# Mixing stage of each layer reworked: group softmax statistics, broadcast of the combination weights, and order and buffers of the gates and branch projections

A Trainium2 kernel in Tile, reviewed for correctness before it was run.

## The reference

~~~python
import jax, jax.numpy as jnp
from jax import lax
import numpy as np
D_MODEL = 1024
BATCH = 1
SEQ = 512
DEPTH = 2
HEAD_DIM = 64
DIL_PAIRS = ((128, 1), (512, 4), (2048, 16))
N_DIL_GROUPS = len(DIL_PAIRS)
DIL_HEADS_PER_GROUP = 4
DIL_HEADS = N_DIL_GROUPS * DIL_HEADS_PER_GROUP
SB_HEADS = 4
DIL_WIDTH = DIL_HEADS * HEAD_DIM
SB_WIDTH = SB_HEADS * HEAD_DIM
DIL_OUT_WIDTH = DIL_HEADS_PER_GROUP * HEAD_DIM
N_BRANCHES = 2
IN_COLS = 3 * DIL_WIDTH + 3 * SB_WIDTH + N_BRANCHES * D_MODEL
D_FF = 2816
CONV_WIDTH = 3
ROPE_THETA = 500000.0
ROPE_DIM = HEAD_DIM // 4
Q_BLOCK = 128
NORM_EPS = 1e-5
MAX_POS_OFFSET = 4096
MASK_VALUE = -1e30
kernel_name = "hybrid_dilated_stickbreaking_convffn"
def rms_norm(x, gain):
    xf = x.astype(jnp.float32)
    xf = xf * lax.rsqrt(jnp.mean(xf * xf, axis=-1, keepdims=True) + NORM_EPS)
    return (xf * gain.astype(jnp.float32)).astype(x.dtype)
def rope_tables(positions, dtype):
    inv_freq = ROPE_THETA ** (-jnp.arange(0, ROPE_DIM, 2, dtype=jnp.float32) / ROPE_DIM)
    ang = positions.astype(jnp.float32)[..., None] * inv_freq
    return (jnp.cos(ang)[:, :, None, None, :].astype(dtype),
            jnp.sin(ang)[:, :, None, None, :].astype(dtype))
def apply_partial_rope(x, cos, sin):
    half = ROPE_DIM // 2
    x1, x2, rest = x[..., :half], x[..., half:ROPE_DIM], x[..., ROPE_DIM:]
    return jnp.concatenate([x1 * cos - x2 * sin, x2 * cos + x1 * sin, rest], axis=-1)
def dilated_attention(q, k, v):
    b, s = q.shape[0], q.shape[1]
    n_blocks = s // Q_BLOCK
    scale = HEAD_DIM ** -0.5
    qs = [q[:, :, g] for g in range(N_DIL_GROUPS)]
    ks = [k[:, :, g] for g in range(N_DIL_GROUPS)]
    vs = [v[:, :, g] for g in range(N_DIL_GROUPS)]
    def block(t0):
        t = t0 + jnp.arange(Q_BLOCK)
        outs, lses = [], []
        for g, (window, dil) in enumerate(DIL_PAIRS):
            n_keys = window // dil + 1
            idx = t[:, None] - dil * jnp.arange(n_keys)[None, :]
            valid = idx >= 0
            idx = jnp.maximum(idx, 0)
            qg = lax.dynamic_slice_in_dim(qs[g], t0, Q_BLOCK, axis=1)
            kg = ks[g][:, idx]
            vg = vs[g][:, idx]
            sc = jnp.einsum('bqhd,bqkhd->bhqk', qg, kg).astype(jnp.float32) * scale
            sc = jnp.where(valid[None, None], sc, MASK_VALUE)
            m = jnp.max(sc, axis=-1, keepdims=True)
            p = jnp.exp(sc - m)
            den = jnp.sum(p, axis=-1)
            o = jnp.einsum('bhqk,bqkhd->bqhd', p, vg.astype(jnp.float32))
            o = o / jnp.transpose(den, (0, 2, 1))[..., None]
            outs.append(o)
            lses.append(m[..., 0] + jnp.log(den))
        o_all = jnp.stack(outs, axis=0)
        w = jax.nn.softmax(jnp.stack(lses, axis=0), axis=0)
        w = jnp.transpose(w, (0, 1, 3, 2))[..., None]
        return jnp.sum(w * o_all, axis=0).astype(q.dtype)
    out = lax.map(block, jnp.arange(n_blocks) * Q_BLOCK)
    return jnp.moveaxis(out, 0, 1).reshape(b, s, DIL_OUT_WIDTH)
def stick_breaking_attention(q, k, v):
    b, s = q.shape[0], q.shape[1]
    n_blocks = s // Q_BLOCK
    scale = HEAD_DIM ** -0.5
    key_pos = jnp.arange(s)
    def block(t0):
        qb = lax.dynamic_slice_in_dim(q, t0, Q_BLOCK, axis=1)
        z = jnp.einsum('bqhd,bkhd->bhqk', qb, k).astype(jnp.float32) * scale
        t = t0 + jnp.arange(Q_BLOCK)
        causal = key_pos[None, :] < t[:, None]
        log_keep = jnp.where(causal, jax.nn.log_sigmoid(-z), 0.0)
        suffix = lax.cumsum(log_keep, axis=3, reverse=True) - log_keep
        attn = jnp.where(causal, jnp.exp(jax.nn.log_sigmoid(z) + suffix), 0.0)
        return jnp.einsum('bhqk,bkhd->bqhd', attn, v.astype(jnp.float32)).astype(q.dtype)
    out = lax.map(block, jnp.arange(n_blocks) * Q_BLOCK)
    return jnp.moveaxis(out, 0, 1).reshape(b, s, SB_WIDTH)
def conv_ffn(h, w_up, conv_w, conv_b, w_down):
    up = h @ w_up
    a, bval = up[..., :D_FF], up[..., D_FF:]
    a = lax.conv_general_dilated(a, conv_w[:, None, :].astype(a.dtype), window_strides=(1,),
                                 padding=((CONV_WIDTH - 1, 0),),
                                 dimension_numbers=('NWC', 'WIO', 'NWC'),
                                 feature_group_count=D_FF) + conv_b
    return (jax.nn.silu(a) * bval) @ w_down
def setup_inputs(seed: int = 0) -> dict:
    key = jax.random.key(seed)
    ks = jax.random.split(key, 16)
    f32 = jnp.float32
    nrm = lambda k, shape, s: jax.random.normal(k, shape, f32) * s
    x = jax.random.normal(ks[0], (BATCH, SEQ, D_MODEL), f32)
    offset = jax.random.randint(ks[1], (BATCH, 1), 0, MAX_POS_OFFSET, dtype=jnp.int32)
    positions = offset + jnp.arange(SEQ, dtype=jnp.int32)[None, :]
    return {
        "x": x,
        "positions": positions,
        "norm_mix": 1.0 + nrm(ks[2], (DEPTH, D_MODEL), 0.05),
        "w_in": nrm(ks[3], (DEPTH, D_MODEL, IN_COLS), D_MODEL ** -0.5),
        "b_gate": nrm(ks[4], (DEPTH, N_BRANCHES * D_MODEL), 0.1),
        "w_proj_a": nrm(ks[5], (DEPTH, DIL_OUT_WIDTH, D_MODEL), DIL_OUT_WIDTH ** -0.5),
        "w_proj_b": nrm(ks[6], (DEPTH, SB_WIDTH, D_MODEL), SB_WIDTH ** -0.5),
        "w_out": nrm(ks[7], (DEPTH, D_MODEL, D_MODEL), D_MODEL ** -0.5),
        "norm_ffn": 1.0 + nrm(ks[8], (DEPTH, D_MODEL), 0.05),
        "w_up": nrm(ks[9], (DEPTH, D_MODEL, 2 * D_FF), D_MODEL ** -0.5),
        "conv_w": nrm(ks[10], (DEPTH, CONV_WIDTH, D_FF), CONV_WIDTH ** -0.5),
        "conv_b": nrm(ks[11], (DEPTH, D_FF), 0.02),
        "w_down": nrm(ks[12], (DEPTH, D_FF, D_MODEL), D_FF ** -0.5),
        "norm_final": 1.0 + nrm(ks[13], (D_MODEL,), 0.05),
    }
def reference(x, positions, norm_mix, w_in, b_gate, w_proj_a, w_proj_b, w_out,
              norm_ffn, w_up, conv_w, conv_b, w_down, norm_final):
    b, s, _ = x.shape
    cos, sin = rope_tables(positions, x.dtype)
    splits = np.cumsum([DIL_WIDTH, DIL_WIDTH, DIL_WIDTH, SB_WIDTH, SB_WIDTH, SB_WIDTH]).tolist()
    for l in range(DEPTH):
        h = rms_norm(x, norm_mix[l])
        proj = h @ w_in[l]
        dq, dk, dv, sq, sk, sv, gate_logits = jnp.split(proj, splits, axis=-1)
        dshape = (b, s, N_DIL_GROUPS, DIL_HEADS_PER_GROUP, HEAD_DIM)
        dq = apply_partial_rope(dq.reshape(dshape), cos, sin)
        dk = apply_partial_rope(dk.reshape(dshape), cos, sin)
        dv = dv.reshape(dshape)
        sshape = (b, s, SB_HEADS, HEAD_DIM)
        y_a = dilated_attention(dq, dk, dv) @ w_proj_a[l]
        y_b = stick_breaking_attention(sq.reshape(sshape), sk.reshape(sshape), sv.reshape(sshape)) @ w_proj_b[l]
        gates = jax.nn.sigmoid(gate_logits + b_gate[l])
        mixed = gates[..., :D_MODEL] * y_a + gates[..., D_MODEL:] * y_b
        x = x + mixed @ w_out[l]
        h = rms_norm(x, norm_ffn[l])
        x = x + conv_ffn(h, w_up[l], conv_w[l], conv_b[l], w_down[l])
    return rms_norm(x, norm_final)
_drawn_inputs = setup_inputs
def setup_inputs(seed=0):
    import zlib
    import numpy as np
    out = dict(_drawn_inputs(seed))
    spreads = {}
    factors = {'b_gate': 2.758, 'conv_b': 4.159}
    for name, (base, spread) in spreads.items():
        noise = np.random.default_rng([zlib.crc32(name.encode()), seed]).standard_normal(out[name].shape)
        drawn = base * np.exp(spread * noise) if base else spread * noise
        out[name] = __import__('jax').numpy.asarray(drawn.astype(out[name].dtype))
    for name, factor in factors.items():
        out[name] = (out[name] * factor).astype(out[name].dtype)
    return out
~~~

## The kernel before

This version passed the check below.

~~~python
import math
from contextlib import ExitStack, nullcontext
import numpy as np
import concourse.bass as bass
import concourse.tile as tile
from concourse import mybir
from concourse._compat import with_exitstack
F32 = mybir.dt.float32
F32R = mybir.dt.float32r
BF16 = mybir.dt.bfloat16
I32 = mybir.dt.int32
AF = mybir.ActivationFunctionType
ALU = mybir.AluOpType
AX = mybir.AxisListType
PSUM = bass.MemoryType.PSUM
L = 2
T = 512
D = 1024
KD = 8
FF = 2816
MF = 22
EPS = 1e-5
NEG = -1e30
GROUPS = (4, 4, 4, 4, 3, 3)
ND = 4
V_PAIRS = ((11, 6), (7, 8))
NRING = 12
NG = 12
NVT = 8
NB = 32
NRAW = 5
H = (slice(0, 256), slice(256, 512))
LNEXP = "natural_log_exp_and_others"
MIX_ORDER = (("gate", 0), ("gate", 1), ("gate", 2), ("p", 0), ("gate", 3), ("p", 1), ("p", 2), ("p", 3))
CONVS = {0: (0, 1, 2, 3), 1: (4, 5)}
RB_K = 5
SS_M, RB_M = 1, 7
NV = 120
MAGIC = 12582912.0
PI_LO = 3.1415925
C_ID, C_M0, C_M2, C_TRI, C_STR, C_INV, C_SGN = 0, 128, 384, 512, 640, 768, 769
C_N = 770
SHUF = [i + 8 if i % 16 < 8 else i - 8 for i in range(32)]
def ffn_order():
    out, prev, g0 = [], None, 0
    for n in GROUPS:
        for i in range(n):
            out.append(("up", g0, n, g0 + i))
            if prev:
                out += [("dn", *prev, c) for c in range(4 * i // n, 4 * (i + 1) // n)]
        prev, g0 = (g0, n), g0 + n
    return out + [("dn", *prev, c) for c in range(2)]
def weight_plan():
    plan = []
    c256 = lambda c: [(256 * c, 256 * c + 256)]
    v = [("in", range(KD), c256(a) + c256(b)) for a, b in V_PAIRS]
    plan.append(v[0])
    for c in (9, 10):
        plan.append(("in", range(KD), c256(c)))
    plan.append(v[1])
    for c in (0, 3, 1, 4, 2, 5):
        plan.append(("in", range(KD), c256(c)))
    for what, mp in MIX_ORDER:
        if what == "gate":
            plan.append(("in", range(KD), c256(12 + mp)))
            plan.append(("in", range(KD), c256(16 + mp)))
        else:
            plan.append(("p", range(4), c256(mp)))
    for c in range(4):
        plan.append(("out", range(KD), c256(c)))
    for what, g0, n, c in ffn_order():
        if what == "up":
            plan.append(("up", range(KD), [(128 * c, 128 * c + 128), (FF + 128 * c, FF + 128 * c + 128)]))
        elif g0 + n < MF:
            plan.append(("dn", range(g0, g0 + n), c256(c)))
        else:
            plan.append(("dn", range(g0, g0 + n), [(512 * c, 512 * c + 512)]))
    return plan
def plan_cols(p):
    return len(p[1]) * sum(b - a for a, b in p[2])
def shape_constants():
    c = np.zeros((128, C_N), np.float32)
    p = np.arange(128)[:, None]
    f = np.arange(128)[None, :]
    c[:, C_ID:C_ID + 128] = p == f
    c[:, C_M0:C_M0 + 128] = np.where(f >= p, 0.0, NEG)
    c[:, C_M0 + 128:C_M0 + 256] = np.where(f <= p, 0.0, NEG)
    c[:, C_M2:C_M2 + 128] = np.where((f <= p) & (p % 4 == f % 4), 0.0, NEG)
    c[:, C_TRI:C_TRI + 128] = np.where(p >= f, -1.0, 0.0)
    c[:, C_STR:C_STR + 128] = np.where(p < f, 0.0, NEG)
    inv = [float.fromhex(h) for h in ("0x1.0p+0", "0x1.8d275ep-3", "0x1.34119p-5", "0x1.ddee9cp-8",
                                      "0x1.72ba44p-10", "0x1.1f91fp-12", "0x1.be2188p-15", "0x1.5a0f4ep-17")]
    for r in range(128):
        c[r, C_INV] = inv[r % 8]
        c[r, C_SGN] = -1.0 if r % 16 < 8 else 1.0
    return c
@with_exitstack
def trunk(ctx: ExitStack, tc: tile.TileContext, xt_d, pos_d, cst_d, vec_d, w_d, out_d):
    nc = tc.nc
    V, S, G, PE = nc.vector, nc.scalar, nc.gpsimd, nc.tensor
    one = ctx.enter_context(tc.tile_pool(name="one", bufs=1))
    wp = ctx.enter_context(tc.tile_pool(name="wp", bufs=3))
    sp = ctx.enter_context(tc.tile_pool(name="sp", bufs=1))
    tp = ctx.enter_context(tc.tile_pool(name="tp", bufs=2))
    dp = ctx.enter_context(tc.tile_pool(name="dp", bufs=1, space=bass.MemoryType.DRAM))
    pa = ctx.enter_context(tc.tile_pool(name="pa", bufs=4, space=PSUM))
    pt = ctx.enter_context(tc.tile_pool(name="pt", bufs=4, space=PSUM))
    cnt = [0]
    def nm(s):
        cnt[0] += 1
        return f"{s}_{cnt[0]}"
    def slot(name, dt=F32):
        return sp.tile([128, 512], dt, tag="g", name=nm(name), bufs=NG)
    def vslot(name, dt=F32):
        return sp.tile([128, 512], dt, tag="v", name=nm(name), bufs=NVT)
    def vslot_r(name):
        return vslot(name, F32R)
    def bslot(name, dt=F32):
        return sp.tile([128, 512], dt, tag="b", name=nm(name), bufs=NB)
    def bslot_r(name):
        return bslot(name, F32R)
    def scratch(name, dt=F32):
        return temp(name, dt, bufs=4, tag="S")
    def temp(name, dt=F32, bufs=None, shape=(128, 512), tag=None):
        return tp.tile(list(shape), dt, tag=tag or name, name=nm(name), bufs=bufs)
    def acc():
        return pa.tile([128, 512], F32, tag="acc", name=nm("acc"))
    def att(name):
        return pt.tile([128, 512], F32, tag="att", name=nm(name))
    cst = one.tile([128, C_N], F32, name="cst")
    vec = one.tile([128, L * NV + 8], F32, name="vec")
    nc.scalar.dma_start(vec, vec_d)
    pre = S.preload_act_table_set(LNEXP)
    x_dram = dp.tile([128, KD, T], F32, name="x_dram")
    def x_tiles():
        return [sp.tile([128, 2, T], F32, tag="x", name=nm("x"), bufs=4) for _ in range(4)]
    xp = x_tiles()
    x = [xp[k // 2][:, k % 2] for k in range(KD)]
    nc.sync.dma_start(xp[0][:, 0], xt_d[:, 0])
    ident = cst[:, C_ID:C_ID + 128]
    ones = one.tile([128, 128], F32, name="ones")
    V.memset(ones, 1.0)
    eps_t = one.tile([128, 1], F32, name="eps_t")
    V.memset(eps_t, EPS)
    half_pi = one.tile([128, 1], F32, name="half_pi")
    V.memset(half_pi, math.pi / 2)
    Ct = one.tile([128, T], F32, name="Ct")
    St = one.tile([128, T], F32, name="St")
    def rope_tables(after):
        pf = temp("pf", tag="s1")
        V.tensor_copy(pf[0:1], pos[0:1])
        ps = att("pos")
        PE.matmul(ps, ones[0:1], pf[0:1], start=True, stop=True)
        ang = temp("t1", tag="s1")
        V.tensor_scalar(ang, ps, cst[:, C_INV:C_INV + 1], None, op0=ALU.mult)
        kf = temp("t2", tag="ss")
        V.tensor_scalar(kf, ang, 1.0 / (2 * math.pi), MAGIC, op0=ALU.mult, op1=ALU.add)
        V.tensor_scalar(kf, kf, -MAGIC, None, op0=ALU.add)
        c1 = 6.28125
        c2 = float(np.float32(np.round((2 * math.pi - c1) * 2.0 ** 20) / 2.0 ** 20))
        c3 = 2 * math.pi - c1 - c2
        for c in (c1, c2, c3):
            V.scalar_tensor_tensor(ang, kf, -c, ang, op0=ALU.mult, op1=ALU.add)
        V.tensor_scalar(ang, ang, PI_LO, -PI_LO, op0=ALU.min, op1=ALU.max)
        ab = temp("t3", tag="ss")
        with tc.issue_after(after):
            S.activation(ab, ang, AF.Abs)
        S.activation(St, ang, AF.Sin)
        last = S.activation(Ct, ab, AF.Sin, bias=half_pi, scale=-1.0)
        V.tensor_scalar(St, St, cst[:, C_SGN:C_SGN + 1], None, op0=ALU.mult)
        return preload(last)
    def nat(ap):
        return ap.rearrange("p (i r) -> p r i", r=4)
    def per(ap):
        return ap.rearrange("p (r i) -> p r i", r=4)
    def norm_split(k, gcol, st):
        h, lo = bslot_r("xh"), bslot_r("xl")
        g = vec[:, gcol + k:gcol + k + 1]
        S.activation(h, x[k], AF.Copy, scale=g)
        V.scalar_tensor_tensor(lo, x[k], g, h.bitcast(F32), op0=ALU.mult, op1=ALU.subtract)
        st["x", k] = (h, lo)
    def slot_r(name):
        return slot(name, F32R)
    def sq_sum(k, st):
        a = st.setdefault("a", [])
        if k < 2:
            a.append(scratch("sqa"))
            S.activation(a[k], x[k], AF.Square)
        else:
            q = temp("sq", tag="ta")
            S.activation(q, x[k], AF.Square)
            (V if k % 2 else G).tensor_tensor(a[k % 2], a[k % 2], q, ALU.add)
    def preload(after):
        with tc.issue_after(after.ins):
            return S.preload_act_table_set(LNEXP)
    last_nv = [None]
    def r_cols(sums, n, pre):
        ps = att("ss")
        for i, a in enumerate(sums):
            for c in range(n):
                PE.matmul(ps[:, c:c + 1], a[:, 128 * c:128 * c + 128], ones[:, 0:1], start=i + c == 0,
                          stop=i == len(sums) - 1, skip_group_check=True)
        v, y, t = (temp(w, shape=(128, 8))[:, :n] for w in ("nv", "ny", "nt"))
        last_nv[0] = V.tensor_scalar(v, ps[:, :n], 1.0 / D, EPS, op0=ALU.mult, op1=ALU.add)
        with tc.issue_after(pre.ins):
            S.activation(y, v, AF.Ln)
        S.activation(y, y, AF.Exp, scale=-0.5)
        V.scalar_tensor_tensor(t, y, -0.5, v, op0=ALU.mult, op1=ALU.mult)
        V.tensor_tensor(t, t, y, ALU.mult)
        V.scalar_tensor_tensor(y, t, 1.5, y, op0=ALU.add, op1=ALU.mult)
        return y
    last_row = [None]
    last_b = []
    def r_rows(y, n):
        rp = att("rb")
        for b in range(n):
            last_row[0] = PE.transpose(rp[:, 128 * b:128 * b + 128], y[:, b:b + 1].to_broadcast([128, 128]), ident)
        return rp
    def rsq(st, pre):
        y = r_cols(st["a"], 4, pre)
        r = one.tile([128, T], F32, tag="rbc", name=nm("rbc"), bufs=1)
        rbc = S.activation(r, r_rows(y, 4), AF.Copy)
        return r, y, rbc
    wpos = [0]
    plan = weight_plan()
    offs = np.cumsum([0] + [plan_cols(p) for p in plan])
    def wraw(what, between=None):
        l, i = divmod(wpos[0], len(plan))
        wpos[0] += 1
        assert plan[i][0] == what
        n, out = plan_cols(plan[i]), []
        for c in range(0, n, 1024):
            e = min(n, c + 1024)
            raw = wp.tile([128, 1024], F32, tag="raw", name=nm("raw"), bufs=NRAW)
            o = int(offs[i]) + c
            if between and c == 0:
                nc.sync.dma_start(raw[:, :512], w_d[l, :, o:o + 512])
                between(0)
                nc.sync.dma_start(raw[:, 512:], w_d[l, :, o + 512:o + 1024])
            else:
                nc.sync.dma_start(raw[:, :e - c], w_d[l, :, o:o + e - c])
            if between:
                between(c // 1024 + 1)
            out += [raw[:, a:min(a + 512, e - c)] for a in range(0, e - c, 512)]
        return out, len(plan[i][1])
    def wsplit(src, n=512):
        hi = wp.tile([128, 512], F32R, tag="w", name=nm("hi"), bufs=NRING)
        lo = wp.tile([128, 512], F32R, tag="w", name=nm("lo"), bufs=NRING)
        S.activation(hi[:, :n], src, AF.Copy)
        V.tensor_tensor(lo[:, :n], src, hi[:, :n].bitcast(F32), ALU.subtract)
        return hi, lo
    def wchunk(what, raw=None):
        raw, nk = raw or wraw(what)
        parts = [wsplit(a, a.shape[1]) for a in raw]
        def get(m, k):
            i = m * nk + k
            return [t[:, i % 4 * 128:i % 4 * 128 + 128] for t in parts[i // 4]]
        return get
    def proj(ps, w, xs, m, k0=0, cols=slice(0, T), after=None):
        n = len(xs)
        ps = ps[:, cols]
        for k in range(n):
            h, lo = xs[k][0][:, cols], xs[k][1][:, cols]
            a, b = w(m, k0 + k)
            with tc.issue_after(after[0]) if after and k >= after[1] else nullcontext():
                PE.matmul(ps, a, h, start=k == 0, stop=False)
                PE.matmul(ps, a, lo, start=False, stop=False)
                last = PE.matmul(ps, b, h, start=False, stop=k == n - 1)
        return last
    def split(src, mk, name):
        h, lo = mk(name + "h"), mk(name + "l")
        S.activation(h, src, AF.Copy)
        V.tensor_tensor(lo, src, h.bitcast(F32), ALU.subtract)
        return h, lo
    def vproj(raw, xs, rt, evict):
        ps = [acc() for _ in range(4)]
        for k in range(KD):
            hi, lo = wsplit(raw[k])
            ops = [(b, x, w) for x, w in ((0, hi), (1, hi), (0, lo)) for b in range(4)]
            if k == KD - 1:
                ops.sort(key=lambda o: o[0])
            for i, (b, x, w) in enumerate(ops):
                PE.matmul(ps[b], xs[k][x][:, 128 * b:128 * b + 128], w, start=k == 0 and x == 0 and w is hi,
                          stop=k == KD - 1 and w is lo)
        for b in range(4):
            S.activation(evict(b), ps[b], AF.Copy, scale=rt[:, b:b + 1])
    def by_residue(src, b, dst):
        for r in range(4):
            (nc.sync if r % 2 else nc.scalar).dma_start(dst[r][32 * b:32 * b + 32], src[r::4])
    def rope(q, k, perm):
        v = nat if perm else lambda a: a
        p = per if perm else lambda a: a
        parts = [(16 * (4 * a + 2 * i + j), o[i][64 * j:64 * j + 16]) for a, o in enumerate((q, k)) for i in range(2)
                 for j in range(2)]
        o, t = temp("rot", bufs=1), temp("rott", bufs=1)
        for c, src in parts:
            nc.sync.dma_start(o[c:c + 16], src)
        V.stream_shuffle(t, o, SHUF)
        V.tensor_tensor(p(t), p(t), v(St), ALU.mult)
        V.tensor_tensor(p(o), p(o), v(Ct), ALU.mult)
        V.tensor_tensor(o, o, t, ALU.add)
        for c, dst in parts:
            nc.sync.dma_start(dst, o[c:c + 16])
    def b_ops(hk, BT, eng=G):
        def pair(n, k, src, dst, c):
            hi, lo = dst[0][:, c], dst[1][:, c]
            S.activation(hi, src, AF.Copy)
            last_b.append(V.tensor_tensor(lo, src, hi.bitcast(F32), ALU.subtract))
            if n:
                BT[n, k] = hi, lo
        def plain(k):
            t = bslot_r("Bh"), bslot_r("Bl")
            pair(None, k, hs[k], t, slice(0, T))
            for j in range(2):
                BT[f"{1 + k // 4}{j + 1}", k % 4] = [a[:, H[j]] for a in t]
        tu = [temp("T", tag="s1") for _ in range(2)]
        hs = []
        for k in range(KD):
            hs.append(hk(k))
            if k < 4:
                if k % 2 == 0:
                    t = bslot_r("Bh"), bslot_r("Bl")
                pair("11", k, hs[k][:, H[0]], t, H[k % 2])
        q = {(i, j, k): hs[4 * i + k][:, H[j]] for i in range(2) for j in range(2) for k in range(4)}
        yield
        for n, d, a, b in (("1", (0, 0), (0, 1), (0, 0)), ("2", None, (1, 1), (0, 0)), ("3", (0, 1), (1, 1), (0, 1)),
                           ("4", None, (1, 0), None)):
            if n == "4":
                for k in range(4, KD):
                    plain(k)
            for k in range(4):
                if k % 2 == 0:
                    t = bslot_r("Bh"), bslot_r("Bl")
                t2 = tu[k // 2][:, H[k % 2]]
                o = q[(*d, k)] if d else t2
                eng.tensor_tensor(o, q[(*a, k)], q[(*b, k)] if b else t2, ALU.subtract)
                pair(n, k, o, t, H[k % 2])
            if n in ("2", "3"):
                yield
        yield
    def sprod(ps, w, BT, n, start):
        a, b = w
        for k in range(4):
            hi, lo = BT[n, k]
            c = slice(128 * k, 128 * k + 128)
            PE.matmul(ps, a[:, c], hi, start=start and k == 0, stop=False, skip_group_check=True)
            PE.matmul(ps, a[:, c], lo, start=False, stop=False, skip_group_check=True)
            PE.matmul(ps, b[:, c], hi, start=False, stop=k == 3, skip_group_check=True)
    def strassen(raw, BT, out, v=lambda a: a):
        a11, a12, a21, a22 = raw
        X, Y, Z, W = (acc()[:, 0:256] for _ in range(4))
        S1 = temp("ss")
        s1 = temp("s1")
        p1, U2 = s1[:, H[0]], s1[:, H[1]]
        G.tensor_tensor(S1, a21, a22, ALU.add)
        sprod(X, wsplit(a11), BT, "11", True)
        S.activation(p1, X, AF.Copy)
        G.tensor_tensor(a21, a11, a21, ALU.subtract)
        V.tensor_tensor(a11, S1, a11, ALU.subtract)
        sprod(Y, wsplit(a11), BT, "2", True)
        V.tensor_tensor(U2, Y, p1, ALU.add)
        sprod(Z, wsplit(S1), BT, "1", True)
        V.tensor_tensor(p1, Z, U2, ALU.add)
        sprod(W, wsplit(a21), BT, "3", True)
        V.tensor_tensor(out(1, 1), v(W), v(p1), ALU.add)
        sprod(X, wsplit(a12), BT, "21", False)
        S.activation(out(0, 0), v(X), AF.Copy)
        G.tensor_tensor(a11, a12, a11, ALU.subtract)
        sprod(Z, wsplit(a11), BT, "22", False)
        V.tensor_tensor(out(0, 1), v(Z), v(U2), ALU.add)
        sprod(W, wsplit(a22), BT, "4", False)
        V.tensor_tensor(out(1, 0), v(W), v(U2), ALU.add)
    def bc(ap, n):
        return ap[:, None, :].to_broadcast([128, n, ap.shape[1]])
    def dil_unit(q, k, vv, us, kbs, mask, mst, dst, num):
        nu, nb = len(us), len(kbs) // len(us)
        W, n = nb * 128, 2 * nu
        u0 = us[0]
        nps = att("num").rearrange("p (n t) -> p n t", n=4)
        pTs = []
        pss = [att("qk") for _ in range(2)]
        for i in range(n):
            u, k0 = us[i // 2], kbs[i // 2 * nb] * 128
            for j in range(2):
                rows = slice(64 * j, 64 * j + 64)
                PE.matmul(pss[j][:, i * W:(i + 1) * W], q[i % 2][rows, u * 128:(u + 1) * 128], k[i % 2][rows, k0:k0 + W],
                          start=True, stop=True)
        for j in range(2):
            sc = scratch("sc")
            scv = sc[:, :n * W].rearrange("p (n w) -> p n w", n=n)
            V.scalar_tensor_tensor(scv, pss[j][:, :n * W].rearrange("p (n w) -> p n w", n=n), 0.125, bc(mask, n),
                                   op0=ALU.mult, op1=ALU.add)
            mj = mst[:, u0:u0 + nu, j::2]
            V.tensor_reduce(mj, scv.rearrange("p (a i) w -> p a i w", i=2), AX.X, ALU.max)
            ng = temp("ng", shape=(128, 4))
            V.tensor_scalar(ng[:, :n].rearrange("p (a i) -> p a i", i=2), mj, -1.0, None, op0=ALU.mult)
            ptp = att("pt").rearrange("p (n t) -> p n t", n=4)
            for i in range(n):
                S.activation(scv[:, i], scv[:, i], AF.Exp, bias=ng[:, i:i + 1],
                             accum_out=dst[:, us[i // 2], 2 * (i % 2) + j:2 * (i % 2) + j + 1])
                for b in range(nb):
                    PE.transpose(ptp[:, i * nb + b], scv[:, i, b * 128:(b + 1) * 128], ident)
            pT = temp("pT", shape=(128, 514), bufs=3, tag="au")[:, 0:512].rearrange("p (n t) -> p n t", n=4)
            S.activation(pT[:, :n * nb], ptp[:, :n * nb], AF.Copy)
            pTs.append(pT)
        for i in range(n):
            for b in range(nb):
                for j in range(2):
                    h = 2 * (i % 2) + j
                    PE.matmul(nps[64 * j:64 * j + 64, i], vv[kbs[i // 2 * nb + b]][:, h * 64:(h + 1) * 64],
                              pTs[j][:, i * nb + b], start=b == 0, stop=b == nb - 1, skip_group_check=True)
        for pr in range(2):
            S.activation(num[pr][:, u0 * 128:(u0 + nu) * 128].rearrange("p (a t) -> p a t", a=nu), nps[:, pr:n:2],
                         AF.Copy)
    def sb_pair(q, k, vv, pr):
        pv = att("pv")
        R = [None, None]
        Rs = [None, None]
        for i in (3, 2, 1, 0):
            n = T - 128 * i
            zs = []
            for j in range(2):
                r0 = 64 * j
                z = att("z")[:, :n]
                PE.matmul(z, k[pr][r0:r0 + 64, i * 128:(i + 1) * 128], q[pr][r0:r0 + 64, i * 128:], start=True,
                          stop=False, skip_group_check=True)
                zs.append(z)
            for j in range(2):
                PE.matmul(zs[j][:, :128], id_b, str_b, start=False, stop=False, skip_group_check=True)
            As = []
            for j in range(2):
                z = zs[j]
                e = temp("e", tag="ta")[:, :n]
                S.activation(e, z, AF.Abs)
                S.activation(e, e, AF.Exp, scale=-1.0)
                S.activation(e, e, AF.Ln, bias=1.0)
                s = scratch("sp")[:, :n]
                V.scalar_tensor_tensor(s, z, 0.0, e, op0=ALU.max, op1=ALU.add)
                sh, sl = slot_r("sh")[:, :n], slot_r("sl")[:, :n]
                S.activation(sh, s, AF.Copy)
                V.tensor_tensor(sl, s, sh.bitcast(F32), ALU.subtract)
                PE.matmul(z, tri, sh, start=False, stop=False, skip_group_check=True)
                PE.matmul(z, tri, sl, start=False, stop=i == 3, skip_group_check=True)
                if i < 3:
                    rh, rl = R[j]
                    PE.matmul(z[:, 128:], neg1, rh, start=False, stop=False, skip_group_check=True)
                    PE.matmul(z[:, 128:], neg1, rl, start=False, stop=True, skip_group_check=True)
                a = temp("A", tag="tb")[:, :n]
                S.activation(a, z, AF.Exp)
                As.append(a)
                if i == 3:
                    R[j] = (sh, sl)
                elif i:
                    G.tensor_tensor(s[:, 128:], s[:, 128:], Rs[j], ALU.add)
                    rh = temp("rh", F32R, shape=(128, 514), bufs=3, tag="au")[:, :n]
                    rl = slot_r("rl")[:, :n]
                    S.activation(rh, s, AF.Copy)
                    V.tensor_tensor(rl, s, rh.bitcast(F32), ALU.subtract)
                    R[j] = (rh, rl)
                Rs[j] = s
            for j in range(2):
                h = 2 * pr + j
                PE.matmul(pv[64 * j:64 * j + 64, i * 128:], vv[i][:, h * 64:(h + 1) * 64], As[j],
                          start=i == 3, stop=i == 0, skip_group_check=True)
        return split(pv, slot_r, "yb")
    vcol = lambda l: l * NV
    st = {}
    def load_x(i):
        if i == 0:
            nc.sync.dma_start(xp[0][:, 1], xt_d[:, 1])
        elif i < 4:
            nc.sync.dma_start(xp[i], xt_d[:, 2 * i:2 * i + 2])
    first = wraw("in", load_x)
    nc.sync.dma_start(cst, cst_d)
    pos = temp("pos", I32, tag="ss")
    nc.sync.dma_start(pos[0:1], pos_d)
    for k in range(KD):
        norm_split(k, vcol(0), st)
        sq_sum(k, st)
    tri = one.tile([128, 128], F32R, name="tri")
    V.tensor_copy(tri, cst[:, C_TRI:C_TRI + 128])
    neg1 = one.tile([128, 128], F32R, name="neg1")
    V.tensor_scalar(neg1, ones, -1.0, None, op0=ALU.mult)
    id_b = one.tile([128, 128], BF16, name="id_b")
    V.tensor_copy(id_b, ident)
    str_b = one.tile([128, 128], BF16, name="str_b")
    V.tensor_copy(str_b, cst[:, C_STR:C_STR + 128])
    def final_out(j, rp, tiles):
        for i in tiles:
            o = slot("o").rearrange("p (k t) -> p k t", k=2)
            V.tensor_tensor(o, xp[i][:, :, H[j]], rp[:, None, :].to_broadcast([128, 2, 256]), ALU.mult)
            (nc.sync if i % 2 else nc.scalar).dma_start(out_d[:, 2 * i:2 * i + 2, H[j]], o)
    for l in range(L):
        b0 = vcol(l)
        c_ffn, c_bg, c_cw, c_cb = b0 + 8, b0 + 16, b0 + 32, b0 + 98
        xs = [st["x", k] for k in range(KD)]
        r, rt, rbc = rsq(st, pre)
        va, vb = ([vslot("v") for _ in range(4)] for _ in range(2))
        vproj((first or wraw("in"))[0], xs, rt, lambda b: va[b])
        first = None
        def sb_qk(sc, late):
            w = wchunk("in")
            o = []
            for m in range(2):
                ps = acc()
                proj(ps, w, xs, m)
                t = slot("sbq")
                V.scalar_tensor_tensor(t, ps, sc, r, op0=ALU.mult, op1=ALU.mult)
                o.append(t)
            return o
        q = sb_qk(0.125, False)
        kk = sb_qk(1.0, True)
        stg = {}
        def stage(b):
            stg[b] = scratch("stg")
            return stg[b]
        vproj(wraw("in")[0], xs, rt, stage)
        for b in range(4):
            by_residue(stg[b], b, vb)
        vv = [t[:, 0:256] for t in va]
        if l == 0:
            rope_tables(rbc.ins)
        yb = [sb_pair(q, kk, vv, pr) for pr in range(2)]
        def hx(k):
            V.scalar_tensor_tensor(x[k], x[k], vec[:, b0 + k:b0 + k + 1], r, op0=ALU.mult, op1=ALU.mult)
            return x[k]
        BT = {}
        for _ in b_ops(hx, BT):
            pass
        gqk = {}
        gv = [[t[:, 256:512] for t in va]] + [[t[:, 256 * g:256 * g + 256] for t in vb] for g in range(2)]
        def group_qk(g, i):
            perm = g > 0
            if g < 2:
                o = sp.tile([128, 2, T], F32, tag="x", name=nm("qk"), bufs=4)
                o = [o[:, i] for i in range(2)]
            else:
                o = [bslot("qk") for _ in range(2)]
            if perm:
                strassen(wraw("in")[0], BT, lambda i, j: per(o[i])[:, :, 64 * j:64 * j + 64], nat)
            else:
                strassen(wraw("in")[0], BT, lambda i, j: o[i][:, H[j]])
            gqk[g, i] = o
            if i:
                rope(gqk[g, 0], o, perm)
        mst, dst = ([temp(f"{n}{g}", shape=(128, 4, 4)) for g in range(3)] for n in ("mst", "dst"))
        num = [[slot("num") for _ in range(2)] for _ in range(3)]
        tri_m = cst[:, C_M0 + 128:C_M0 + 256]
        def units(g, us):
            a = (gqk[g, 0], gqk[g, 1], gv[g])
            o = (mst[g], dst[g], num[g])
            if g:
                dil_unit(*a, us, us, cst[:, C_M2:C_M2 + 128] if g == 2 else tri_m, *o)
            else:
                for u in us:
                    dil_unit(*a, (u,), (u - 1, u) if u else (0,), cst[:, C_M0:C_M0 + 256] if u else tri_m, *o)
        group_qk(0, 0)
        group_qk(0, 1)
        for g in range(3):
            units(g, (0, 1))
            if g < 2:
                group_qk(g + 1, 0)
            units(g, (2, 3))
            if g < 2:
                group_qk(g + 1, 1)
        ml = temp("ml", shape=(128, 3, 2, 16))
        for g in range(3):
            dflat, mflat = dst[g].rearrange("p a b -> p (a b)"), mst[g].rearrange("p a b -> p (a b)")
            ld = temp("ld", shape=(128, 16))
            S.activation(ld, dflat, AF.Ln)
            V.tensor_copy(ml[:, g, 0], mflat)
            V.tensor_tensor(ml[:, g, 1], mflat, ld, ALU.add)
        m0 = temp("m0", shape=(128, 4, 2, 4))
        for j in range(2):
            V.tensor_copy(m0[:, :, j], ml[:, 0, j].rearrange("p (b h) -> p b h", b=4))
        ps = att("tr0")
        for b in range(4):
            PE.transpose(ps[0:8, b * 128:(b + 1) * 128], m0[:, b].rearrange("p a b -> p (a b)"), ident)
        rows = scratch("rows")
        V.tensor_copy(per(rows[0:8]), nat(ps[0:8]))
        ps = att("tr1")
        for u in range(4):
            PE.transpose(ps[:, u * 8:(u + 1) * 8], rows[0:8, u * 128:(u + 1) * 128], ident[0:8, 0:8])
        for j in range(2):
            V.tensor_copy(ml[:, 0, j].rearrange("p (b h) -> p b h", b=4),
                          ps[:, :32].rearrange("p (b j h) -> p b j h", b=4, j=2)[:, :, j])
        mx = temp("mx", shape=(128, 16))
        V.tensor_tensor(mx, ml[:, 0, 1], ml[:, 1, 1], ALU.max)
        V.tensor_tensor(mx, mx, ml[:, 2, 1], ALU.max)
        ex = temp("ex", shape=(128, 3, 2, 16))
        mxb = mx[:, None, :].to_broadcast([128, 6, 16])
        V.tensor_tensor(ex.rearrange("p g j n -> p (g j) n"), ml.rearrange("p g j n -> p (g j) n"), mxb, ALU.subtract)
        last_exp = S.activation(ex, ex, AF.Exp)
        sm = temp("sm", shape=(128, 16))
        V.tensor_tensor(sm, ex[:, 0, 1], ex[:, 1, 1], ALU.add)
        V.tensor_tensor(sm, sm, ex[:, 2, 1], ALU.add)
        V.reciprocal(sm, sm)
        V.tensor_tensor(ex[:, :, 0], ex[:, :, 0], sm[:, None, :].to_broadcast([128, 3, 16]), ALU.mult)
        uu = {}
        for pr in range(2):
            for g in (1, 2, 0):
                e = scratch("uu")
                u4 = ex[:, g, 0].rearrange("p (u h) -> p u h", h=4)[:, :, 2 * pr:2 * pr + 2]
                u4 = u4[:, :, :, None].to_broadcast([128, 4, 2, 64])
                ev = e.rearrange("p (u h c) -> p u h c", u=4, h=2)
                if g == 2:
                    S.activation(ev, u4, AF.Copy)
                else:
                    V.tensor_copy(ev, u4)
                uu[g, pr] = e
        ya = []
        for pr in range(2):
            a = slot("ya")
            for g in (1, 2, 0):
                ps = att("ub")
                for u in range(4):
                    PE.transpose(ps[:, u * 128:(u + 1) * 128], uu[g, pr][:, u * 128:(u + 1) * 128], ident)
                n = num[g][pr]
                if g == 1:
                    V.tensor_tensor(a, ps, n, ALU.mult)
                else:
                    t = temp("t0", tag="ta")
                    if g == 2:
                        V.tensor_tensor(t, ps, n, ALU.mult)
                        V.tensor_tensor(a, a, t, ALU.add)
                    else:
                        V.tensor_tensor(per(t), per(ps), nat(n), ALU.mult)
                        b_ = temp("t1", tag="tb")
                        V.tensor_tensor(nat(b_), per(a), per(t), ALU.add)
            ya.append(split(b_, slot_r, "ya"))
        gts, mixed = {}, []
        def gates(mp):
            if mp in (1, 2):
                o = [sp.tile([128, 2, T], F32, tag="x", name=nm("gp"), bufs=4) for _ in range(2)]
                gt = [o[i // 2][:, i % 2] for i in range(4)]
            else:
                gt = [slot("gp") if mp == 3 else sp.tile([128, 512], F32, tag="g0", name=nm("gp"), bufs=4) for _ in range(4)]
            for br in range(2):
                strassen(wraw("in")[0], BT, lambda i, j: gt[2 * br + i][:, H[j]])
                for j in range(2):
                    t = gt[2 * br + j]
                    c = c_bg + 8 * br + 2 * mp + j
                    with tc.issue_after(last_exp.ins):
                        last = S.activation(t, t, AF.Sigmoid, bias=vec[:, c:c + 1])
            gts[mp] = gt
            return last
        def merge(mp):
            w, gt = wchunk("p"), gts[mp]
            for j in range(2):
                for br, y in enumerate((ya, yb)):
                    ps = att("yp")
                    proj(ps, w, y, j, k0=2 * br)
                    V.tensor_tensor(gt[2 * br + j], ps, gt[2 * br + j], ALU.mult)
                V.tensor_tensor(gt[j], gt[j], gt[2 + j], ALU.add)
                mixed.append(split(gt[j], vslot_r if mp < 2 else bslot_r, "mx"))
        for what, mp in MIX_ORDER:
            if what == "gate":
                last_act = gates(mp)
            else:
                merge(mp)
            if (what, mp) == ("gate", 2):
                xp = x_tiles()
                for i in range(4):
                    nc.sync.dma_start(xp[i], (x_dram if l else xt_d)[:, 2 * i:2 * i + 2])
                    x[2 * i:2 * i + 2] = [xp[i][:, 0], xp[i][:, 1]]
        st = {}
        pre = preload(last_act)
        for m in range(KD):
            if m % 2 == 0:
                w = wchunk("out")
            ps = acc()
            proj(ps, w, mixed, m % 2)
            V.tensor_tensor(x[m], ps, x[m], ALU.add)
            norm_split(m, c_ffn, st)
            sq_sum(m, st)
        xs = [st["x", k] for k in range(KD)]
        r, rt, rbc = rsq(st, pre)
        BT = {}
        def hk(k):
            h = (vslot if k < NVT else slot)("h")
            V.scalar_tensor_tensor(h, x[k], vec[:, c_ffn + k:c_ffn + k + 1], r, op0=ALU.mult, op1=ALU.mult)
            return h
        stage = b_ops(hk, BT, V)
        ups = {}
        def up(m):
            if m < ND:
                au = sp.tile([128, 512], F32, tag="g0", name=nm("au"), bufs=4)
                gt = scratch("gt")
                w = wchunk("up")
                for j, (o, ps) in enumerate(((au, acc()), (gt, acc()))):
                    proj(ps, w, xs, j, after=(last_row[0].ins, 0 if m else RB_K) if m + j and m < 2 else None)
                    V.tensor_tensor(o, ps, r, ALU.mult)
            else:
                gt = temp("gt", tag="tb")
                au = temp("au", shape=(128, 514), bufs=3)
                strassen(wraw("up")[0], BT, lambda i, j: (gt if i else au)[:, H[j]])
            ups[m] = au, gt
        def conv(m):
            au, gt = ups[m]
            cw = [vec[:, c_cw + 22 * j + m:c_cw + 22 * j + m + 1] for j in range(3)]
            cv = temp("cv", tag="ta")
            S.activation(cv, au[:, 0:512], AF.Identity, scale=cw[2], bias=vec[:, c_cb + m:c_cb + m + 1])
            with tc.issue_after(last_b[-1].ins) if m < ND else nullcontext():
                V.scalar_tensor_tensor(cv[:, 1:512], au[:, 0:511], cw[1], cv[:, 1:512], op0=ALU.mult, op1=ALU.add)
            V.scalar_tensor_tensor(cv[:, 2:512], au[:, 0:510], cw[0], cv[:, 2:512], op0=ALU.mult, op1=ALU.add)
            last = S.activation(cv, cv, AF.Silu)
            V.tensor_tensor(gt, gt, cv, ALU.mult)
            gs[m] = split(gt, vslot_r if m % 4 == 3 else slot_r, "g")
            return last
        st, gs = {}, {}
        for what, g0, n, c in ffn_order():
            if what == "up":
                if c < ND:
                    next(stage)
                up(c)
                if c == ND - 1:
                    for _ in stage:
                        pass
                elif c >= ND:
                    for m in CONVS.get(c - ND, (c,)):
                        last_act = conv(m)
                continue
            ys = [gs[m] for m in range(g0, g0 + n)]
            if g0 + n < MF:
                w = wchunk("dn")
                for j in range(2):
                    m = 2 * c + j
                    ps = att("dn")
                    proj(ps, w, ys, j)
                    V.tensor_tensor(x[m], ps, x[m], ALU.add)
                continue
            if c == 0:
                pre = preload(last_act)
                ws = []
            ws.append(wchunk("dn"))
            if l + 1 < L:
                for m in range(4 * c, 4 * c + 4):
                    ps = att("dn")
                    proj(ps, ws[c], ys, m % 4)
                    V.tensor_tensor(x[m], ps, x[m], ALU.add)
                    if m % 2:
                        nc.scalar.dma_start(x_dram[:, m - 1:m + 1], xp[m // 2])
                    norm_split(m, vcol(l + 1), st)
                    sq_sum(m, st)
            elif c == 1:
                g = L * NV
                for j in range(2):
                    sums = []
                    for m in range(KD):
                        ps, xm = att("dn"), x[m][:, H[j]]
                        last = proj(ps, ws[m // 4], ys, m % 4, cols=H[j])
                        V.tensor_tensor(xm, ps[:, H[j]], xm, ALU.add)
                        q = (scratch("sqa") if m == 0 else temp("sq", tag="ta"))[:, 0:256]
                        S.activation(q, xm, AF.Square)
                        S.activation(xm, xm, AF.Copy, scale=vec[:, g + m:g + m + 1])
                        if m in (0, KD - 1):
                            sums.append(q)
                        else:
                            (G if m in (2, 4) else V).tensor_tensor(sums[0], sums[0], q, ALU.add)
                        if j and m in (SS_M, RB_M):
                            with tc.issue_after(last.ins):
                                if m == SS_M:
                                    y = r_cols(prev, 2, pre)
                                else:
                                    rp = r_rows(y, 2)[:, 0:256]
                                    final_out(0, rp, range(2))
                    prev = sums
                y = r_cols(sums, 2, pre)
                with tc.issue_after(last_nv[0].ins):
                    final_out(0, rp, (2, 3))
                final_out(1, r_rows(y, 2)[:, 0:256], range(4))
def kernel(x, positions, norm_mix, w_in, b_gate, w_proj_a, w_proj_b, w_out, norm_ffn, w_up, conv_w, conv_b, w_down,
           norm_final):
    import concourse.bacc as _bacc
    import concourse.tile as _tile
    from concourse import mybir as _mybir
    from concourse.bass_utils import run_bass_kernel_spmd as _run
    A = np.asarray
    con = np.ascontiguousarray
    cols = lambda a: A(a).reshape(-1, 128).T
    vec = np.concatenate(
        [b for l in range(L) for b in (cols(A(norm_mix)[l]), cols(A(norm_ffn)[l]), cols(A(b_gate)[l]),
                                       cols(A(conv_w)[l]), cols(A(conv_b)[l]))] + [cols(norm_final)], axis=1)
    mats = {"in": A(w_in), "p": np.concatenate([A(w_proj_a), A(w_proj_b)], axis=1), "out": A(w_out), "up": A(w_up),
            "dn": A(w_down)}
    def chunk(name, ks, rng):
        w = mats[name].reshape(L, -1, 128, mats[name].shape[2])[:, ks.start:ks.stop]
        w = np.concatenate([w[..., a:b] for a, b in rng], axis=3)
        if len(rng) == 2 and name == "in":
            return w.transpose(0, 2, 1, 3).reshape(L, 128, -1)
        w = w.reshape(L, len(ks), 128, -1, 128)
        return w.transpose(0, 2, 3, 1, 4).reshape(L, 128, -1)
    arrays = {
        "xt": con(A(x).reshape(T, KD, 128).transpose(2, 1, 0)),
        "pos": con(A(positions).reshape(1, T)),
        "cst": shape_constants(),
        "vec": con(vec),
        "w": con(np.concatenate([chunk(*p) for p in weight_plan()], axis=2)),
    }
    nc = _bacc.Bacc("TRN2", target_bir_lowering=False, num_devices=1, dynamic_dma_scratch_size=512)
    args = [nc.dram_tensor(f"in_{n}_dram", a.shape, _mybir.dt.from_np(a.dtype), kind="ExternalInput").ap()
            for n, a in arrays.items()]
    out = nc.dram_tensor("out_0_dram", (128, KD, T), F32, kind="ExternalOutput").ap()
    with _tile.TileContext(nc, schedule_with_timeline_sim=True) as tc:
        trunk(tc, *args, out)
    r = _run(nc, [{f"in_{n}_dram": a for n, a in arrays.items()}], core_ids=[0])
    return con(r.results[0]["out_0_dram"].transpose(2, 1, 0)).reshape(1, T, D)
~~~

## The change

The change shortens the path from the dilated attention to the mixed branches. Softmax statistics of each group are computed as soon as that group's units are done, and the combination weights are broadcast by the PE transpose reading `ex` directly, with no staging copies. All gate logits are produced before any merge. The sigmoids move into the merges, which take the stick-breaking branch first and run in the order 1, 2, 0, 3. Slot pools are reassigned to fit: the gates of `mp` 3 go to tag `v`, all of `mixed` goes to tag `b`, and the residual reload follows merge 2.

~~~diff
--- before.py
+++ after.py
@@ -30,9 +30,9 @@
 NB = 32
 NRAW = 5
 H = (slice(0, 256), slice(256, 512))
 LNEXP = "natural_log_exp_and_others"
-MIX_ORDER = (("gate", 0), ("gate", 1), ("gate", 2), ("p", 0), ("gate", 3), ("p", 1), ("p", 2), ("p", 3))
+MIX_ORDER = (("gate", 0), ("gate", 1), ("gate", 2), ("gate", 3), ("p", 1), ("p", 2), ("p", 0), ("p", 3))
 CONVS = {0: (0, 1, 2, 3), 1: (4, 5)}
 RB_K = 5
 SS_M, RB_M = 1, 7
 NV = 120
@@ -553,8 +553,31 @@
                 dil_unit(*a, us, us, cst[:, C_M2:C_M2 + 128] if g == 2 else tri_m, *o)
             else:
                 for u in us:
                     dil_unit(*a, (u,), (u - 1, u) if u else (0,), cst[:, C_M0:C_M0 + 256] if u else tri_m, *o)
+        ml = temp("ml", shape=(128, 3, 2, 16))
+        def stats(g):
+            mflat = mst[g].rearrange("p a b -> p (a b)")
+            ld = temp("ld", shape=(128, 16))
+            S.activation(ld, dst[g].rearrange("p a b -> p (a b)"), AF.Ln)
+            if g:
+                V.tensor_copy(ml[:, g, 0], mflat)
+                V.tensor_tensor(ml[:, g, 1], mflat, ld, ALU.add)
+                return
+            m0 = temp("m0", shape=(128, 4, 2, 4))
+            b4 = lambda t: t.rearrange("p (b h) -> p b h", b=4)
+            V.tensor_copy(m0[:, :, 0], b4(mflat))
+            V.tensor_tensor(m0[:, :, 1], b4(mflat), b4(ld), ALU.add)
+            ps = att("tr0")
+            for b in range(4):
+                PE.transpose(ps[0:8, b * 128:(b + 1) * 128], m0[:, b].rearrange("p a b -> p (a b)"), ident)
+            rows = scratch("rows")
+            V.tensor_copy(per(rows[0:8]), nat(ps[0:8]))
+            ps = att("tr1")
+            for u in range(4):
+                PE.transpose(ps[:, u * 8:(u + 1) * 8], rows[0:8, u * 128:(u + 1) * 128], ident[0:8, 0:8])
+            for j in range(2):
+                V.tensor_copy(b4(ml[:, 0, j]), ps[:, :32].rearrange("p (b j h) -> p b j h", b=4, j=2)[:, :, j])
         group_qk(0, 0)
         group_qk(0, 1)
         for g in range(3):
             units(g, (0, 1))
@@ -562,29 +585,9 @@
                 group_qk(g + 1, 0)
             units(g, (2, 3))
             if g < 2:
                 group_qk(g + 1, 1)
-        ml = temp("ml", shape=(128, 3, 2, 16))
-        for g in range(3):
-            dflat, mflat = dst[g].rearrange("p a b -> p (a b)"), mst[g].rearrange("p a b -> p (a b)")
-            ld = temp("ld", shape=(128, 16))
-            S.activation(ld, dflat, AF.Ln)
-            V.tensor_copy(ml[:, g, 0], mflat)
-            V.tensor_tensor(ml[:, g, 1], mflat, ld, ALU.add)
-        m0 = temp("m0", shape=(128, 4, 2, 4))
-        for j in range(2):
-            V.tensor_copy(m0[:, :, j], ml[:, 0, j].rearrange("p (b h) -> p b h", b=4))
-        ps = att("tr0")
-        for b in range(4):
-            PE.transpose(ps[0:8, b * 128:(b + 1) * 128], m0[:, b].rearrange("p a b -> p (a b)"), ident)
-        rows = scratch("rows")
-        V.tensor_copy(per(rows[0:8]), nat(ps[0:8]))
-        ps = att("tr1")
-        for u in range(4):
-            PE.transpose(ps[:, u * 8:(u + 1) * 8], rows[0:8, u * 128:(u + 1) * 128], ident[0:8, 0:8])
-        for j in range(2):
-            V.tensor_copy(ml[:, 0, j].rearrange("p (b h) -> p b h", b=4),
-                          ps[:, :32].rearrange("p (b j h) -> p b j h", b=4, j=2)[:, :, j])
+            stats(g)
         mx = temp("mx", shape=(128, 16))
         V.tensor_tensor(mx, ml[:, 0, 1], ml[:, 1, 1], ALU.max)
         V.tensor_tensor(mx, mx, ml[:, 2, 1], ALU.max)
         ex = temp("ex", shape=(128, 3, 2, 16))
@@ -595,27 +598,17 @@
         V.tensor_tensor(sm, ex[:, 0, 1], ex[:, 1, 1], ALU.add)
         V.tensor_tensor(sm, sm, ex[:, 2, 1], ALU.add)
         V.reciprocal(sm, sm)
         V.tensor_tensor(ex[:, :, 0], ex[:, :, 0], sm[:, None, :].to_broadcast([128, 3, 16]), ALU.mult)
-        uu = {}
-        for pr in range(2):
-            for g in (1, 2, 0):
-                e = scratch("uu")
-                u4 = ex[:, g, 0].rearrange("p (u h) -> p u h", h=4)[:, :, 2 * pr:2 * pr + 2]
-                u4 = u4[:, :, :, None].to_broadcast([128, 4, 2, 64])
-                ev = e.rearrange("p (u h c) -> p u h c", u=4, h=2)
-                if g == 2:
-                    S.activation(ev, u4, AF.Copy)
-                else:
-                    V.tensor_copy(ev, u4)
-                uu[g, pr] = e
         ya = []
         for pr in range(2):
             a = slot("ya")
             for g in (1, 2, 0):
                 ps = att("ub")
                 for u in range(4):
-                    PE.transpose(ps[:, u * 128:(u + 1) * 128], uu[g, pr][:, u * 128:(u + 1) * 128], ident)
+                    c = 4 * u + 2 * pr
+                    PE.transpose(ps[:, u * 128:(u + 1) * 128],
+                                 ex[:, g, 0, c:c + 2][:, :, None].to_broadcast([128, 2, 64]), ident)
                 n = num[g][pr]
                 if g == 1:
                     V.tensor_tensor(a, ps, n, ALU.mult)
                 else:
@@ -627,43 +620,44 @@
                         V.tensor_tensor(per(t), per(ps), nat(n), ALU.mult)
                         b_ = temp("t1", tag="tb")
                         V.tensor_tensor(nat(b_), per(a), per(t), ALU.add)
             ya.append(split(b_, slot_r, "ya"))
-        gts, mixed = {}, []
+        gts, mixed = {}, {}
         def gates(mp):
             if mp in (1, 2):
                 o = [sp.tile([128, 2, T], F32, tag="x", name=nm("gp"), bufs=4) for _ in range(2)]
                 gt = [o[i // 2][:, i % 2] for i in range(4)]
             else:
-                gt = [slot("gp") if mp == 3 else sp.tile([128, 512], F32, tag="g0", name=nm("gp"), bufs=4) for _ in range(4)]
+                gt = [vslot("gp") if mp else sp.tile([128, 512], F32, tag="g0", name=nm("gp"), bufs=4) for _ in range(4)]
             for br in range(2):
                 strassen(wraw("in")[0], BT, lambda i, j: gt[2 * br + i][:, H[j]])
+            gts[mp] = gt
+        def merge(mp):
+            w, gt = wchunk("p"), gts[mp]
+            for br, y in ((1, yb), (0, ya)):
                 for j in range(2):
                     t = gt[2 * br + j]
                     c = c_bg + 8 * br + 2 * mp + j
                     with tc.issue_after(last_exp.ins):
                         last = S.activation(t, t, AF.Sigmoid, bias=vec[:, c:c + 1])
-            gts[mp] = gt
-            return last
-        def merge(mp):
-            w, gt = wchunk("p"), gts[mp]
-            for j in range(2):
-                for br, y in enumerate((ya, yb)):
                     ps = att("yp")
                     proj(ps, w, y, j, k0=2 * br)
-                    V.tensor_tensor(gt[2 * br + j], ps, gt[2 * br + j], ALU.mult)
+                    V.tensor_tensor(t, ps, t, ALU.mult)
+            for j in range(2):
                 V.tensor_tensor(gt[j], gt[j], gt[2 + j], ALU.add)
-                mixed.append(split(gt[j], vslot_r if mp < 2 else bslot_r, "mx"))
+                mixed[2 * mp + j] = split(gt[j], bslot_r, "mx")
+            return last
         for what, mp in MIX_ORDER:
             if what == "gate":
-                last_act = gates(mp)
+                gates(mp)
             else:
-                merge(mp)
-            if (what, mp) == ("gate", 2):
+                last_act = merge(mp)
+            if (what, mp) == ("p", 2):
                 xp = x_tiles()
                 for i in range(4):
                     nc.sync.dma_start(xp[i], (x_dram if l else xt_d)[:, 2 * i:2 * i + 2])
                     x[2 * i:2 * i + 2] = [xp[i][:, 0], xp[i][:, 1]]
+        mixed = [mixed[k] for k in range(KD)]
         st = {}
         pre = preload(last_act)
         for m in range(KD):
             if m % 2 == 0:
~~~

## The check

The check is the build for the chip, then a run in the instruction-level simulator with its race detector on. The run must end, and the outputs must be finite and agree with the reference within bounds. The ways it can end:

A. it passes
B. a data race: two accesses to the same memory (SBUF, PSUM or DRAM) that nothing orders, a PSUM bank conflict among them
C. a semaphore race: a wait that different increments can meet, or an increment or clear that is not ordered with a wait and can change what the wait sees
D. deadlock or hang: instructions wait on each other for ever, whether the build finds the cycle, the simulator stops, or the run times out
E. NaN or inf turns up in an output or on the way
F. wrong values: finite, but they differ from the reference by more than the check allows
G. a read of memory that was never written or still holds another tile's data, or an access out of bounds
H. the build refuses the kernel: no space, an operand or instruction that the hardware rules do not allow, or a check of the builder such as low-precision accumulation
I. the chip stops the program with an error

## The review, before the run

**Slots, tag `b` (32).** `b_ops` makes 4 tiles for "11", 8 for `plain` and 16 for "1" to "4", which is 28. `bslot("qk")` for group 2 adds 4, giving exactly 32 during attention. The four qk tiles die with `units(2, (2, 3))`. `mixed[2 * mp + j] = split(gt[j], bslot_r, "mx")` now takes 16 tiles. Every merge follows `("gate", 3)`, the last reader of `BT`, so those 28 can drain. In the output loop the 16 `mixed` tiles coexist with 14 from `norm_split` before the last projection, a total of 30.

**Tag `v` (8).** `va` and `vb` take all eight, and the last reads of `vb` are in the last unit. Gate 3 then takes four through `vslot("gp") if mp`, and they die in merge 3. The FFN's eight `h` tiles come later.

**Tag `x` (4).** The qk tiles of groups 0 and 1 are dead by gate 1. Gates 1 and 2 take two tiles each. `x_tiles()` now sits at `("p", 2)`, after merges 1 and 2 have read both pairs, so the reload DMAs wait only on earlier code. The first use of the new `x` is the output loop.

**Tags `g0` and `g`.** Gate 0 holds four `g0` tiles until merge 0, and the FFN's `au` comes later. In `g`, `yb` takes 4, `num` 6 and `a` 1, which is 11 of 12. Three `num` tiles and `a` are dead before `split(b_, slot_r, "ya")`.

**Statistics moved into the loop.** `stats(g)` follows both `units` calls of its group, so all 16 columns of `mst[g]` and `dst[g]` are written. The chain `tr0`, `rows`, `tr1` must get its `att` and `S` slots before group 1's units. It needs only group 0's results, so it can stall but cannot form a cycle. `m0[:, :, 1]` equals `mflat + ld`, as before, with matching [128,4,4] views. All six planes of `ml` are written before `mx` and `ex` read them. Ln and Exp share a table set.

**Weights and indices.** `weight_plan` and the trace both follow `MIX_ORDER`, and chunk columns depend on `mp`, so the reordered merges fetch the right data. `wchunk("p")` keeps four ring tiles of twelve, and `get(j, 2 * br + k)` selects the right branch half. Bias column `c_bg + 8 * br + 2 * mp + j` matches `gt[2 * br + j]`. `mixed` is rebuilt in key order before `proj`, so it matches the rows of `w_out`.

**Ordering of engines.** In a merge the sigmoid writes `t` on ScalarE, then VectorE multiplies by `ps`. Both go through tracked tiles. `issue_after(last_exp.ins)` points backwards, so it adds no cycle. `last_act` is now the last traced sigmoid, in merge 3, so the preload still trails it.

**Direct transpose, the least trusted place.** `ex[:, g, 0, c:c + 2][:, :, None].to_broadcast([128, 2, 64])` is a three-dimensional stationary operand with an inner step of 0. With `c = 4 * u + 2 * pr`, its 128 columns are two heads of 64, the same values that `uu` held. `r_rows` already transposes a step-0 broadcast, but only a two-dimensional one. The pattern keeps partitions in dim 0 and only adds element steps, which the Trainium skill's SBUF page allows for TensorE operands. The stationary size is 128 columns and the dtype stays fp32 on both sides. The remaining risk is a builder shape check that wants a two-dimensional input. No line of the kernel closes this.

**Numerics.** The arithmetic is unchanged apart from branch order in a merge. The final sum is still `gt[j] + gt[2 + j]`.

**PSUM.** `ub`, `tr0`, `tr1` and `yp` each fill one bank and are read through tracked tiles, as before. No new tag or larger tile appears, so space does not grow.

Chances: A 78%, B 2%, C 1%, D 5%, E 1%, F 3%, G 1%, H 8%, I 1%.

Forecast: A

## The result

The version was refused by the build.

~~~text
AssertionError: matmul: the stationary operand (lhsT) lowers to [[96, 128], [1, 2], [0, 64]], which must be a [K, M] pattern with exactly one free dimension (got 3 dims including the partition dim); slice or rearrange lhsT so its free dims merge (the compiler back end: "RHS AP can only have one free dimension")
  line 799, in kernel: trunk(tc, *args, out)
  line 609, in trunk: PE.transpose(ps[:, u * 128:(u + 1) * 128],
~~~

## The repair

A later version passed the same check. Against the failing version:

~~~diff
--- before.py
+++ after.py
@@ -604,10 +604,12 @@
             a = slot("ya")
             for g in (1, 2, 0):
                 ps = att("ub")
+                e = scratch("uu")
+                u4 = ex[:, g, 0].rearrange("p (u h) -> p u h", h=4)[:, :, 2 * pr:2 * pr + 2]
+                V.tensor_copy(e.rearrange("p (u h c) -> p u h c", u=4, h=2),
+                              u4[:, :, :, None].to_broadcast([128, 4, 2, 64]))
                 for u in range(4):
-                    c = 4 * u + 2 * pr
-                    PE.transpose(ps[:, u * 128:(u + 1) * 128],
-                                 ex[:, g, 0, c:c + 2][:, :, None].to_broadcast([128, 2, 64]), ident)
+                    PE.transpose(ps[:, u * 128:(u + 1) * 128], e[:, u * 128:(u + 1) * 128], ident)
                 n = num[g][pr]
                 if g == 1:
                     V.tensor_tensor(a, ps, n, ALU.mult)
~~~

## Why

**The fault.** The build stops while tracing this call in the `ya` loop:

`PE.transpose(ps[:, u * 128:(u + 1) * 128], ex[:, g, 0, c:c + 2][:, :, None].to_broadcast([128, 2, 64]), ident)`

The message shows that the second argument of `PE.transpose`, the data, becomes the stationary operand (lhsT) of a matmul. It must be a [K, M] pattern: partitions and exactly one free dimension.

**How the printed pattern arises.** `ex` has shape (128, 3, 2, 16), so one partition's row is 3 · 2 · 16 = 96 elements. That gives `[96, 128]`, the partition dimension. The slice `c:c + 2` takes two neighbouring heads, giving `[1, 2]`. The added axis, broadcast to 64, gives `[0, 64]`.

Two free dimensions, each of count above 1, merge into one only if the outer step equals the inner step times the inner count. Here that would need 1 = 0 · 64, which is false. Each head value is repeated 64 times before the pattern moves on by one, and one step and count cannot say that. So two free dimensions remain, three with the partitions, as in "got 3 dims including the partition dim".

`g`, `u` and `pr` change only the start offset. Every one of these calls therefore has the same illegal pattern, and the first one traced raises: layer 0, `pr` = 0, `g` = 1, `u` = 0. Everything traced before it, including the moved `stats(g)`, raised nothing, and no simulation ran.

**Why similar calls pass.** `r_rows` transposes `y[:, b:b + 1].to_broadcast([128, 128])`. One column broadcast is one free dimension of step 0 and count 128. `m0[:, b].rearrange("p a b -> p (a b)")` has 2 by 4 contiguous values, which merge into 8 with step 1. The score transposes read a plain run of 128 columns. A step of 0 is not the offence; a second free dimension that cannot merge is.

**The repair.** It allocates `e = scratch("uu")` for each `g` and `pr` and expands the weights with `V.tensor_copy`. The multi-dimensional broadcast `u4[:, :, :, None].to_broadcast([128, 4, 2, 64])` is now the input of a VectorE copy. `e` holds 4 · 2 · 64 = 512 contiguous values per partition.

The transpose then reads `e[:, u * 128:(u + 1) * 128]`, which has one free dimension, step 1, count 128. The columns are the same two heads of 64 each, so the values are unchanged. This is a cure: the operand becomes legal and the check is still in force.

The version before the change staged the same way, in a separate loop ahead of the transposes, with ScalarE making the copy for `g == 2`. The repair stages inside the loop and uses VectorE for all three groups. Neither difference bears on the refused pattern. Whether the old separate loop would also pass with the new merge order was not run.

**What had no part in it.** The new `MIX_ORDER`, `stats(g)` inside the group loop, the sigmoids in `merge`, the slots moved between tags, the later `x_tiles()` and the `mixed` dictionary are all untouched by the repair. The version containing them passed, so none of them causes a failure of this check.

**Not settled.** The evidence does not show whether transposing one head at a time, a single broadcast of 64, would be accepted (not run). It also does not show what the repair's extra copies cost in time.

## On a chip

The program was refused before any code for the chip existed, so it could do no harm there. The message attributes the rule to the compiler back end ("RHS AP can only have one free dimension"); what the silicon would do with such a stationary operand is not shown.

## The review in hindsight

The review singled out the right call as "the least trusted place" and described the operand correctly as three-dimensional with an inner step of 0. It even named "a builder shape check that wants a two-dimensional input", yet gave H 8% and forecast A.

The step that went wrong is: "The pattern keeps partitions in dim 0 and only adds element steps, which the Trainium skill's SBUF page allows for TensorE operands." That page says where an operand's partitions come from and how later dimensions are read. It lists stationary operands among its measured reads with a later step of one row, but it does not state how many free dimensions a stationary operand may have. A general encoding rule was taken as permission for one operand role.

The review also noted that `r_rows` is precedent only for a two-dimensional broadcast and wrote "No line of the kernel closes this", then left the suspicion at 8%. The code pointed the other way. All other transposed operands have one free dimension, `m0[:, b]` is flattened with `"p a b -> p (a b)"` before its transpose, and the removed lines flattened this very broadcast into `e`. The merge test, 1 against 0 · 64, takes one line and shows that the pattern cannot collapse. This was not proof of a refusal, but it made H far more likely than 8%.

## What to carry to other kernels

When a change removes a staging copy and feeds a view straight to a transpose or matmul, write out the view's [step, count] list and merge it: where both counts are above 1, an outer dimension folds into the inner one only if its step equals the inner step times the inner count. Outside the DoubleRow modes, a stationary operand, which includes the data input of `PE.transpose` here, must end with exactly one free dimension. One broadcast column passes; several columns each repeated do not, and the repair here copies them into contiguous memory first. A neighbouring call with a simpler pattern is no precedent.
